# A change to a kernel

A Trainium2 kernel in raw Bass. Each change is traced through the code before it is run; then its result is given, and at the end why.

## The inputs

From the reference program:

~~~python
D_MODEL = 1024
BATCH = 1
SEQ = 512
DEPTH = 2
N_MIXERS = 2
PLE_DIM = 256
CONV_DIM = D_MODEL
CONV_WIDTH = 31
HEAD_DIM = 64
HEADS_PER_GROUP = 8
DILATION_GROUPS = ((128, 1), (512, 4), (2048, 16))
N_GROUPS = len(DILATION_GROUPS)
QKV_DIM = N_GROUPS * HEADS_PER_GROUP * HEAD_DIM
ATTN_OUT_DIM = HEADS_PER_GROUP * HEAD_DIM
BLOCK = 128
ROPE_THETA = 500000.0
ROT_DIM = HEAD_DIM // 4
EPS = 1e-6
NEG_INF = -1e30
N_CONV_LAYERS = (DEPTH + 1) // 2
N_ATTN_LAYERS = DEPTH // 2
OUT_SCALE = (2.0 * DEPTH) ** -0.5
PLE_SCALE = 0.5
DEPTH_2 = 1
CHUNK = 64
ATT_HEADS = 8
ATT_KV_HEADS = 2
ATT_HEAD_DIM = 64
IDX_HEADS = 8
IDX_HEAD_DIM = 64
TOPK_MAX = 256
Q_BLOCK = 128
MLSTM_HEADS = 4
MLSTM_QK_DIM = 64
MLSTM_V_DIM = 128
CONV_WIDTH_2 = 4
MIX_A = ATT_HEADS * ATT_HEAD_DIM
MIX_B = MLSTM_HEADS * MLSTM_V_DIM
D_FF = 2816
D_IN = sum(SPLIT_WIDTHS)
_drawn_inputs = setup_inputs
def setup_inputs(seed=0):
    out = dict(first_inputs(seed))
    for name, value in second_inputs(seed + 1).items():
        if name != "x":
            out[name + "_2"] = value
    return out
def setup_inputs(seed=0):
    import zlib
    import numpy as np
    out = dict(_drawn_inputs(seed))
    spreads = {}
    factors = {'norm_g': 7.191,
     'conv_dw_b': 5.406,
     'conv_ln_g': 8.0,
     'conv_ln_b': 8.0,
     'attn_q_norm': 8.0,
     'attn_k_norm': 8.0,
     'ple_norm_g': 33.731,
     'ffn1_norm_2': 5.276,
     'mix_norm_2': 3.849,
     'q_norm_2': 94.389,
     'k_norm_2': 92.637,
     'idx_k_norm_2': 112.232,
     'conv_b_2': 28.871,
     'b_i_2': 200.0,
     'b_f_2': 39.472,
     'm_head_norm_2': 64.0,
     'ffn2_norm_2': 23.702}
    for name, (base, spread) in spreads.items():
        noise = np.random.default_rng([zlib.crc32(name.encode()), seed]).standard_normal(out[name].shape)
        drawn = base * np.exp(spread * noise) if base else spread * noise
        out[name] = __import__('jax').numpy.asarray(drawn.astype(out[name].dtype))
    for name, factor in factors.items():
        out[name] = (out[name] * factor).astype(out[name].dtype)
    return out
~~~

## The kernel

This version passes the check below. Parts that the changes do not touch are left out, as marked.

~~~python
from collections import defaultdict
from contextlib import ExitStack, contextmanager
import numpy as np
import concourse.bass as bass
from concourse import mybir
P = 128
S = 512
D = 1024
KC = D // P
RING = 4
AHEAD = 3
EPS = 1e-6
# ... lines 13 to 43 left out
READS = (8, 8, 8, 8, 40, 4, 8, FF, 8, 28, 16, 4, 8, FF, 8)
TILES = (25, 4, 8, 8, 40, 4, 8, 2 * FF, 24, 28, 16, 4, 8, 2 * FF, 24)
TILES0 = [sum(TILES[:n]) for n in range(15)]
READ0 = [4 + sum(READS[:n]) for n in range(15)]
# ... lines 48 to 71 left out
    def up(self, sem, by=1):
# ... lines 73 to 76 left out
        before = dict(self.n)
# ... lines 78 to 90 left out
V_TILES = (7, 8, 9)
SUM_SLOT = {t + 1: n for n, t in enumerate(QK_TILES)}
V_SLOT = {t + 1: g for g, t in enumerate(V_TILES)}
# ... lines 94 to 115 left out
def build(nc, weights, x_in, ple_in, pos_in, params_in, consts_in, masks_in, out, spill):
    ctx = ExitStack()
    with ctx:
# ... lines 119 to 198 left out
        read_out = sem("read_out")
# ... lines 200 to 270 left out
        def begin(k, stage):
            k.n[tile_done], k.n[read_out] = TILES0[stage], READ0[stage]
# ... lines 273 to 276 left out
                if v and s not in (tile_done, read_out, "prep", "tile") and s not in landed + lo_landed:
# ... lines 278 to 357 left out
        def _(sp):
# ... lines 359 to 374 left out
            for m in range(KC):
                sp.wait_ge(read_out, READ0[LAST] + m + 1)
# ... lines 377 to 379 left out
        def _(pool):
# ... lines 381 to 412 left out
            for c in range(4):
                for j in range(SLOTS):
                    if j in QK_TILES:
# ... lines 416 to 418 left out
                        pool.wait_ge(read_out, READ0[4] + SLOTS * c + j + 1)
# ... lines 420 to 429 left out
        def _(act):
# ... lines 431 to 442 left out
                    act.wait_ge(tile_done, k.at("prep", 1 - RING))
# ... lines 444 to 448 left out
            def prep():
                prep_hi()
                prep_low()
            def prep_rates(tiles, **more):
                return {"prep": tiles, **{landed[s]: 4 * tiles for s in range(RING)}}
# ... lines 454 to 483 left out
            def new_x(m, n, hi, gain, made, order=None):
                act.wait_ge(made, k.up(made))
                if hi is not None:
                    for j in range(m, m + n):
                        dst, src = hi[:, j, :], X[:, j, :]
                        if order is not None:
                            dst, src = residues(dst), order(src)
                        act.activation(dst, src, ACT.Copy, scale=col(gain, j)).then_inc(split_hi, 1)
# ... lines 492 to 502 left out
            def ple(hi, gain, order=None):
# ... lines 504 to 506 left out
                for u in range(KC):
# ... lines 508 to 513 left out
                    new_x(u, 1, hi, gain, x_new, order)
            def adds_to_x(parts, hi, gain, squared=True, between=None, keep=False):
                for u in range(KC):
# ... lines 517 to 520 left out
                    if squared:
                        new_x(u, 1, hi, gain, read_out)
# ... lines 523 to 582 left out
                                   scale=col("taps", 32 * c + CONV_W - 1 - t)).then_inc(taps_begun, 1)
                copy(cv_yh[:, c % 2, PAD:PAD + S], cv_a[:, c % 2, :])
                act.activation(cv_yl[:, c % 2, PAD:PAD + S].bitcast(F32R), cv_a[:, c % 2, :], ACT.Copy, scale=-1.0)\
                    .then_inc(y_hi, 1)
                k.up(y_hi)
                prep()
                if c < KC - 1:
                    make_diag(c)
                prep()
                if c < KC - 1:
                    conv_gate(c + 1)
                    prep()
                if c in PLE_AT:
                    m = PLE_AT.index(c)
                    act.wait_ge(ple_loaded, 32)
                    copy(pl_hi[:, m, :], pl_raw[:, m, :])
                    act.activation(pl_lo[:, m, :].bitcast(F32R), pl_raw[:, m, :], ACT.Copy, scale=-1.0)\
                        .then_inc(ple_hi, 1)
                act.wait_ge(tile_done, CONV_DONE["g", c])
                act.activation(cv_G[:, c, :], ps[:, 4, :], ACT.Silu).then_inc(gate_out, 1)
                k.up(gate_out)
            prep()
            prep()
            k.up(y_done, KC)
            stage_end(act, "act", k, 0)
            begin(k, 1)
            def projected(t):
                act.wait_ge(tile_done, k.up(tile_done))
                for q in range(2):
                    at = 4 * (t % 2) + 2 * q
                    src = ps[:, 4 * (t == 2) + 2 * q:4 * (t == 2) + 2 * q + 2, :]
                    dst = pl_P0[:, at:at + 2, :] if t < 2 else (pl_half, pl_raw)[t - 2][:, 2 * q:2 * q + 2, :]
                    copy(dst, src).then_inc(read_out, 1)
                    k.up(read_out)
                if t >= 2:
                    act.wait_ge(read_out, k.at(read_out))
                    act.dma_start(spill[:, 4 * (t - 2):4 * (t - 2) + 4, :], (pl_half, pl_raw)[t - 2][:, :, :])\
                        .then_inc(spilled, 16)
            k.up(pe_out)
            logs()
            act.wait_ge(y_done, k.at(y_done))
            projected(0)
            for c in range(KC):
                act.wait_ge(n_done, k.up(n_done))
                square(cv_Y[:, c, :])
                if c == 3:
                    prep()
            guess(7, 1.0 / D, sq_used, KC)
            for c in range(KC + 1):
                if c < KC:
                    act.wait_ge(tmp_done, k.up(tmp_done))
                    act.activation(sq[:, c % 2, :], tmp[:, c % 2, :], ACT.Silu, bias=col("ln_b", c))\
                        .then_inc(act_out, 1)
                    k.up(act_out)
                if c:
                    split(H_hi[:, c - 1, :], src=cv_Y[:, c - 1, :])
                if c == 1:
                    projected(1)
# ... lines 641 to 647 stand in the diff
            begin(k, 2)
            def angles(u):
                if u == KC - 1:
                    act.wait_ge(angles_done, 2)
# ... lines 652 to 658 stand in the diff
            ple(H_hi, "norm_g1", by_residue)
            stage_end(act, "act", k, 3)
            begin(k, 4)
            act.wait_ge(spilled, 32)
            act.dma_start(at_mask[:, :, :], masks_in).then_inc(mask_loaded, 16)
            k.up(dve_out)
            normed = k.n[n_done]
            def exps(a, n):
                for u in pair_units(n):
                    act.wait_ge(m_done, UNITS * a + u + 1)
                    st, probs = at_st[:, u % 4, :], unit_home(a, u)
                    act.activation(probs, probs, ACT.Exp, bias=st[:, 1:2], accum_out=st[:, 2:3]).then_inc(e_done, 1)
            def turned_out(a, n):
                used = UNITS * a + 2 * n - 2 * (a == 3 and n > 0)
                if used:
                    act.wait_ge(o_done, used)
                for u in pair_units(n):
                    act.wait_ge(t_done, UNITS * a + u + 1)
                    turned = ps[:, turned_bank(u), :]
                    bands = turned[:, 0:2 * (P + HALF_BAND)].rearrange("p (h x) -> p h x", h=2)[:, :, 0:P]
                    home = turned_home(a, u)
                    copy(home[:, 0:NQ * HEAD].rearrange("p (b h q) -> p h b q", h=2, q=QB),
                         bands.rearrange("p h (b q) -> p h b q", q=QB))
                    copy(home[:, NQ * HEAD:PT_COLUMNS], turned[:, WINDOW:S]).then_inc(pt_done, 1)
            def values_out(pair, v):
                act.wait_ge(v_turned, GROUPS * pair + v + 1)
                copy(at_V[:, 3 * (pair % 2) + v, :], ps[:, 1, :]).then_inc(v_copied, 1)
            for c in range(4):
                a = c - 1
                for j in range(SLOTS):
                    if c == 0 and j == 0:
                        prep()
                        logs()
                        guess(4, 1.0 / D)
                    if j - 1 in SUM_SLOT:
                        k.up(sq_used)
                        guess_var()
                    if j == 9:
                        values_out(c, 0)
                        exps(c, 0)
                    if a >= 0:
                        if j < 2:
                            values_out(a, 1 + j)
                        if j in (0, 2, 4, 6):
                            turned_out(a, j // 2)
                        if j in (1, 3, 5):
                            exps(a, (j + 1) // 2)
                        if j == 8:
                            split(at_Yh[:, a, :], 0)
                    if c or j:
                        prep()
                    k.up(tile_done)
                    k.up(read_out)
                    if j == GATE_TILE:
                        act.wait_ge(read_out, k.at(read_out))
                        act.activation(at_SG[:, c % 2, :], at_SG[:, c % 2, :], ACT.Silu).then_inc(gated, 1)
                        k.up(gated)
                        logs()
                    elif j in V_TILES:
                        pass
                    else:
                        if j == 0 and c:
                            act.wait_ge(read_out, k.at(read_out, -1))
                        act.wait_ge(tile_done, k.at(tile_done))
                        raw = at_raw[:, 6 * (c % 2) + QK_TILES.index(j), :]
                        copy(raw, ps[:, slot_bank(j), :]).then_inc(read_out, 1)
                        act.wait_ge(read_out, k.at(read_out))
                        square(raw)
            values_out(3, 1)
            turned_out(3, 0)
            exps(3, 1)
            values_out(3, 2)
# ... lines 731 to 736 stand in the diff
            attention_over(k, unit=(m_done, e_done, t_done, pt_done, o_done), chunk=(n_done,))
            stage_end(act, "act", k, 4)
            begin(k, 5)
# ... lines 740 to 746 stand in the diff
            stage_end(act, "act", k, 6)
            begin(k, 7)
            ffn_up()
            stage_end(act, "act", k, 7)
            begin(k, 8)
            act.wait_ge(restored, 16)
            adds_to_x(3, H_hi, "mix", keep=True)
            stage_end(act, "act", k, 8)
            begin(k, 9)
            prep()
            logs()
            guess(4, 1.0 / D)
            prep()
            for c in range(KC):
                split(N_hi[:, c, :], c % 2)
                if c == 3:
                    prep()
            prep()
            k.up(tile_done, RAW_TILES)
            k.up(read_out, RAW_TILES)
            def exps(u):
                n = P * (SPARSE_UNITS[u][2] + 1)
                act.wait_ge(m_done, k.up(m_done))
                act.activation(ds_P[:, u % 2, 0:n], ds_P[:, u % 2, 0:n], ACT.Exp, bias=ds_st[:, u, 1:2],
                               accum_out=ds_st[:, u, 2:3]).then_inc(e_done, 1)
                k.up(e_done)
            for t in range(13):
                if t == 2:
                    act.wait_ge(small_turned, 1)
                    act.activation(IW[:, :, 0:8], ps[:, 4, :].rearrange("p (b r) -> p b r", r=P)[:, :, 0:8],
                                   ACT.Copy, scale=(HEAD ** -0.5) * (8 ** -0.5)).then_inc(small_copied, 1)
                if t == 2:
                    act.wait_ge(conv_done, t - 1)
                    act.activation(ml_U[:, t - 2, :], ml_h[:, :], ACT.Silu).then_inc(xc_done, 1)
                if t == 6:
                    act.wait_ge(gates_in, 1)
                    logs()
                    link(act.activation(ml_m[0:MH, :], ml_g[:, 1, :], ACT.Abs))
                    link(act.activation(ml_m[0:MH, :], ml_m[0:MH, :], ACT.Exp, scale=-1.0))
                    act.activation(ml_m[0:MH, :], ml_m[0:MH, :], ACT.Ln, bias=1.0).then_inc(logs_done, 1)
                if t == IDX_TILE + 2:
                    guess(4, 1.0 / HEAD, sq_used)
                if t == 10:
                    act.wait_ge(small_turned, 2)
                    copy(ml_cT[:, :, 0:4], ps[:, 4, 0:16].rearrange("p (b h) -> p b h", h=4)).then_inc(small_copied, 1)
                if t == 12:
                    act.wait_ge(v_turned, V0 + 1)
                    copy(ml_U[:, 4, :], ps[:, 5, :]).then_inc(v_copied, 1)
                if t > RAW_TILES:
                    prep()
                if t >= 10:
                    n = P * (t - 8)
                    for h in range(8):
                        act.wait_ge(pe_out, k.up(pe_out))
                        if h >= 2 or t > 10:
                            act.wait_ge(dve_out, k.up(dve_out))
                        act.activation(ds_P[:, h % 2, 0:n], ps[:, 6 + h % 2, 0:n], ACT.Relu).then_inc(act_out, 1)
# ... lines 804 to 914 left out
            begin(k, 11)
            for m in range(4):
                act.activation(gate_a(2 * m, 2), gate_a(2 * m, 2), ACT.Sigmoid).then_inc(gated, 1)
                k.up(gated)
            for m in range(4):
                prep()
                act.wait_ge(tmp_done, k.up(tmp_done))
                copy(m_hi[:, 2 * m:2 * m + 2, :], mb[:, 2 * m:2 * m + 2, :]).then_inc(split_hi, 1)
                k.up(split_hi)
                if m == 1:
                    act.dma_start(X[:, 4:8, :], spill[:, 4:8, :]).then_inc(x_back, 16)
            stage_end(act, "act", k, 11)
            begin(k, 12)
            adds_to_x(1, H_hi, "ffn2")
            stage_end(act, "act", k, 12)
            begin(k, 13)
            ffn_up()
            stage_end(act, "act", k, 13)
            begin(k, 14)
            adds_to_x(3, None, None, squared=False)
            stage_end(act, "act", k, 14)
        @block.vector
        def _(dve):
            k = Counts()
            k.up(x_summed)
            def link(instr):
                instr.then_inc(dve_chain, 1)
                dve.wait_ge(dve_chain, k.up(dve_chain))
            def prep():
                k.up("prep")
            def prep_rates(tiles):
                return {"prep": tiles}
            def newton(bank, scale, to, made=None, times=1):
                k.up(x_totalled if made is None else made, times)
                dve.wait_ge(ln_done, k.up(ln_done))
                link(dve.tensor_scalar(var[:, :], ps[:, bank, :], scale, EPS, ALU.mult, ALU.add))
                dve.wait_ge(r0_done, k.up(r0_done))
                refine(to)
            def refine(to):
                link(dve.tensor_tensor(to[:, :], r0[:, :], r0[:, :], ALU.mult))
                link(dve.scalar_tensor_tensor(to[:, :], to[:, :], -0.5, var[:, :], ALU.mult, ALU.mult))
                dve.scalar_tensor_tensor(to[:, :], to[:, :], 1.5, r0[:, :], ALU.add, ALU.mult).then_inc(rs_done, 1)
                dve.wait_ge(rs_done, k.up(rs_done))
            def head_var(bank):
                dve.wait_ge(sq_used, k.up(sq_used))
                dve.scalar_tensor_tensor(var[:, :], ps[:, bank, :], 1.0 / HEAD, ex[:, :], ALU.mult, ALU.add)\
                    .then_inc(var_done, 1)
                dve.wait_ge(var_done, k.up(var_done))
            def head_newton():
                dve.wait_ge(r0_done, k.up(r0_done))
                refine(rs)
            def sum_x(n=1):
                dve.wait_ge(x_squared, k.up(x_squared))
                for j in range(n):
                    src = r0[:, :] if n == 1 else sq[:, j, :]
                    instr = dve.tensor_tensor(var[:, :], var[:, :], src, ALU.add)
                    if j < n - 1:
# ... lines 972 to 978 stand in the diff
                        dst, src, high = lo[:, j, :], X[:, j, :], hi[:, j, :].bitcast(F32)
                        if order is not None:
                            dst, src, high = residues(dst), order(src), residues(high)
# ... lines 982 to 988 stand in the diff
                dve.wait_ge(made, k.up(made))
            def split(dst, src, hi):
                dve.wait_ge(split_hi, k.up(split_hi))
                dve.tensor_tensor(dst, src, hi.bitcast(F32), ALU.subtract).then_inc(split_lo, 1)
                k.up(split_lo)
            def normed(gain, hi=H_hi, lo=H_lo, between=()):
                for c in range(KC + 1):
                    if c < KC:
                        if c >= 2:
                            dve.wait_ge(split_lo, k.at(split_lo))
                        dve.scalar_tensor_tensor(tmp[:, c % 2, :], X[:, c, :], col(gain, c), rx[:, :], ALU.mult,
                                                 ALU.mult).then_inc(tmp_done, 1)
                        k.up(tmp_done)
                    if c:
                        split(lo[:, c - 1, :], tmp[:, (c - 1) % 2, :], hi[:, c - 1, :])
                    if c in between:
                        between[c]()
            def ple(pl_P, hi, lo, gain, order=None):
                prep()
                newton(4, 1.0 / D, rx)
                link(dve.memset(var[:, :], 0.0))
                for u in range(KC):
                    if u:
                        prep()
                    v = u % 2
                    dve.wait_ge(tile_done, k.up(tile_done))
                    dve.tensor_tensor(tmp[:, v, :], ps[:, bank_of(k.n["prep"] - AHEAD - 1), :], rx[:, :], ALU.mult)\
# ... lines 1016 to 1025 stand in the diff
                    link(dve.memset(var[:, :], 0.0))
                def aside(u):
                    for _ in range(parts):
                        prep()
                    if u and squared:
                        split_x(u - 1, 1, hi, lo, gain)
                    if between is not None:
                        between(u)
                for u in range(KC):
                    bank = bank_of(k.n["prep"] - AHEAD) if parts == 1 else u % 4
                    if u < len(moved):
                        bank += moved[u]
                    first = parts == 1 and u < KC - 1
                    if not first:
                        aside(u)
                    dve.wait_ge(tile_done, k.up(tile_done, parts))
                    add_x(u, 1, ps[:, bank:bank + 1, :], scale, read_out)
                    if first:
                        aside(u)
                if squared:
                    split_x(KC - 1, 1, hi, lo, gain)
            def ffn_up():
                newton(4, 1.0 / D, rx)
                with k.repeat(dve, FF // 2, {scaled: 2, read_out: 2, tmp_done: 2, gated: 2, split_hi: 2, split_lo: 2,
                                             tile_done: 4, **prep_rates(4)}) as i:
                    for j in range(2):
                        prep()
                        dve.wait_ge(tile_done, k.up(tile_done))
                        dve.tensor_tensor(sq[:, j, :], ps[:, bank_of(k.n["prep"] - AHEAD - 1), :], rx[:, :],
                                          ALU.mult).then_inc(scaled, 1)
                        k.up(scaled)
                        prep()
                        dve.wait_ge(tile_done, k.up(tile_done))
                        dve.tensor_tensor(tmp[:, j, :], ps[:, bank_of(k.n["prep"] - AHEAD - 1), :], rx[:, :],
                                          ALU.mult).then_inc(read_out, 1)
                        dve.wait_ge(read_out, k.up(read_out))
                        dve.wait_ge(gated, k.up(gated))
                        dve.tensor_tensor(tmp[:, j, :], sq[:, j, :], tmp[:, j, :], ALU.mult).then_inc(tmp_done, 1)
                        k.up(tmp_done)
                        split(chunk(mid_lo, 2 * i + j), tmp[:, j:j + 1, :], chunk(mid_hi, 2 * i + j))
            for _ in range(4):
                dve.drain().then_inc(read_out, 1)
            dve.drain().then_inc(x_summed, 1)
            begin(k, 0)
            for y in (cv_yh, cv_yl):
                dve.memset(y[:, :, 0:PAD].bitcast(F32), 0.0)
            dve.memset(ones, 1.0).then_inc(ones_made, 1)
            for q, t in ((0, cv_a), (1, cv_acc)):
                dve.wait_ge(x_loaded[q], 16)
                x = X[:, 2 * q:2 * q + 2, :]
                link(dve.tensor_tensor(t[:, :, :], x, x, ALU.mult))
                dve.tensor_tensor(t[:, 0, :], t[:, 0, :], t[:, 1, :], ALU.add).then_inc(first_summed, 1)
            prep()
            prep()
            dve.wait_ge(par_loaded, 16)
            newton(7, 1.0 / D, rx, first_totalled)
            normed("norm_g0")
            prep()
# ... lines 1084 to 1110 left out
                        dve.wait_ge(taps_begun, 2 * c + n + 1)
                        continue
                    w = col("taps", 32 * c + CONV_W - 1 - t)
                    acc = running_sums(c)[:, n % 2, t:S]
                    if n > 3:
                        dve.wait_ge(dve_chain, k.at(dve_chain, -1))
                    dve.scalar_tensor_tensor(acc, a[:, 0:S - t], w, acc, ALU.mult, ALU.add).then_inc(dve_chain, 1)
                    k.up(dve_chain)
            add_sums(KC - 1)
            add_diag(KC - 1)
            for _ in range(TILES[0] + AHEAD - 1 - k.n["prep"]):
                prep()
            k.up(gate_out, KC)
            stage_end(dve, "dve", k, 0)
            begin(k, 1)
            dve.wait_ge(pe_out, k.up(pe_out))
            for c in range(KC):
                dve.scalar_tensor_tensor(cv_Y[:, c, :], ps[:, 6, :], -1.0 / D, cv_Y[:, c, :], ALU.mult, ALU.add)\
                    .then_inc(n_done, 1)
                k.up(n_done)
                if c in (3, 6):
                    prep()
            prep()
            newton(7, 1.0 / D, rs, sq_used, KC)
            for c in range(KC + 2):
                if c < KC:
                    dve.scalar_tensor_tensor(tmp[:, c % 2, :], cv_Y[:, c, :], col("ln_g", c), rs[:, :], ALU.mult,
                                             ALU.mult).then_inc(tmp_done, 1)
                    k.up(tmp_done)
                if 0 <= c - 1 < KC:
                    dve.wait_ge(act_out, k.up(act_out))
                    dve.tensor_tensor(cv_Y[:, c - 1, :], sq[:, (c - 1) % 2, :], cv_G[:, c - 1, :], ALU.mult)\
                        .then_inc(tmp_done, 1)
                    k.up(tmp_done)
                if c >= 2:
                    split(H_lo[:, c - 2, :], cv_Y[:, c - 2, :], H_hi[:, c - 2, :])
                if c == 3:
                    prep()
            k.up(read_out, 8)
            stage_end(dve, "dve", k, 1)
            begin(k, 2)
            def angles(u):
                ang, n, part = rp[:, 1, :], rp[:, 2, :], rp[:, 3, :]
                if u == 1:
                    dve.wait_ge(pos_loaded, 16)
                    link(dve.tensor_copy(residues(part), by_residue(rp[:, 0, :].bitcast(I32))))
                    link(dve.tensor_scalar(ang, part, col("inv_freq"), None, ALU.mult))
                if u in (2, 4):
                    dst, turn = ((at_C[:, :], 0.0), (rp[:, 4, :], 0.25))[u == 4]
                    link(dve.tensor_scalar(n, ang, 1.0 / (2 * np.pi), turn, ALU.mult, ALU.add))
                    link(dve.tensor_scalar(n, n, ROUND, None, ALU.add))
                    link(dve.tensor_scalar(n, n, ROUND, None, ALU.subtract))
                    link(dve.scalar_tensor_tensor(dst, n, -TURN[0], ang, ALU.mult, ALU.add))
                if u in (3, 5):
                    dst, shift = ((at_C[:, :], 0.0), (rp[:, 4, :], float(np.pi / 2)))[u == 5]
                    link(dve.tensor_scalar(dst, dst, shift, None, ALU.add))
                    for turn_part in TURN[1:]:
# ... lines 1168 to 1173 stand in the diff
            ple(pl_P0, H_hi, H_lo, "norm_g1", by_residue)
            stage_end(dve, "dve", k, 3)
            begin(k, 4)
            dve.wait_ge(spilled, 32)
            dve.wait_ge(angles_used, 2)
            dve.memset(at_pair[:, :, :], 0.0)
            for j in range(2):
                link(dve.tensor_tensor(at_st[:, 0, j:j + 1], col(("q_pair", "k_pair")[j]), col("turn"), ALU.mult))
            dve.tensor_scalar(at_T[:, 0, :], at_C[:, :], col("k_norm"), None, ALU.mult)
            dve.tensor_scalar(at_T[:, 1, :], at_S[:, :], at_st[:, 0, 1:2], None, ALU.mult)
            link(dve.tensor_scalar(at_C[:, :], at_C[:, :], col("q_norm"), None, ALU.mult))
            link(dve.tensor_scalar(at_S[:, :], at_S[:, :], at_st[:, 0, 0:1], None, ALU.mult))
            dve.drain().then_inc(dve_out, 1)
            k.up(dve_out)
            def gate(a):
                dve.wait_ge(o_done, UNITS * (a + 1))
                dve.wait_ge(gated, silus + a + 1)
                dve.tensor_tensor(by_residue(tmp[:, 0, :]), residues(ps[:, 6, :]), residues(at_SG[:, a % 2, :]),
                                  ALU.mult)\
                    .then_inc(tmp_done, 1)
                k.up(tmp_done)
                split(at_Yl[:, a, :], tmp[:, 0, :], at_Yh[:, a, :])
            def masked_pair(a, n):
                if a == 0 and n == 0:
                    dve.wait_ge(mask_loaded, 16)
                dve.wait_ge(s_done, PAIRS * a + n + 1)
                for u in pair_units(n):
                    st = at_st[:, u % 4, :]
                    link(dve.tensor_tensor_reduce(
                        out=unit_home(a, u), in0=ps[:, score_bank(a, u), :], in1=at_mask[:, unit_rows(u)[1], :],
                        scale=HEAD ** -0.5, scalar=TAKEN, op0=ALU.add, op1=ALU.max, accum_out=st[:, 0:1]))
                    dve.tensor_scalar(st[:, 1:2], st[:, 0:1], -1.0, None, ALU.mult).then_inc(m_done, 1)
            def normal_pair(a, n):
                for u in pair_units(n):
                    st, probs = at_st[:, u % 4, :], unit_home(a, u)
                    dve.wait_ge(e_done, UNITS * a + u + 1)
                    link(dve.reciprocal(st[:, 3:4], st[:, 2:3]))
                    dve.tensor_scalar(probs, probs, st[:, 3:4], None, ALU.mult).then_inc(p_done, 1)
            silus = k.n[gated]
            k.up(gated, 4)
            for c in range(4):
                a = c - 1
                for j in range(SLOTS):
                    pair = (c, 0) if j == 9 else (a, (j + 1) // 2) if a >= 0 and j in (1, 3, 5) else None
                    if j - 1 in SUM_SLOT:
                        head_var(1)
                    if pair is not None:
                        masked_pair(*pair)
                    prep()
                    if c == 0 and j == 0:
                        newton(4, 1.0 / D, rx)
                        link(dve.tensor_scalar(ex[:, :], var[:, :], EPS, None, ALU.mult))
                    if j - 1 in SUM_SLOT:
                        head_newton()
                    if pair is not None:
                        normal_pair(*pair)
                    if j - 1 in SUM_SLOT:
# ... lines 1231 to 1264 left out
            for m in range(4):
                if m == 3:
                    split_x(4, 2, G_hi, G_lo, "ple_g1")
# ... lines 1268 to 1271 left out
                if m:
                    split_x(6 if m == 3 else 2 * m - 2, 2, G_hi, G_lo, "ple_g1")
# ... lines 1274 to 1388 left out
            for s_ in range(15):
# ... lines 1390 to 1422 left out
                if s_ - 1 in HEAD_SUMS:
                    kind, m = HEAD_SUMS[s_ - 1]
                    head_newton()
                    if kind == "c":
                        src, gain = dsa_chunk(m)
                        dve.scalar_tensor_tensor(src, src, col(gain), rs[:, :], ALU.mult, ALU.mult)\
# ... lines 1429 to 1501 left out
        def _(pe):
# ... lines 1503 to 1523 left out
            def two_tiles(banks, hi, lo, arriving, order, first_done=None):
# ... lines 1525 to 1527 left out
                for which, b in order:
# ... lines 1529 to 1533 left out
                    for q, (w, x) in enumerate(((wh, hi), (wh, lo), (wl, hi))):
# ... lines 1535 to 1568 left out
            def blocks(hi, lo, n=KC, at=0, first=0):
                return [(first + b, hi[:, at + b, :], lo[:, at + b, :]) for b in range(n)]
            def single(hi, lo, arriving=None, least=0, between=None):
                pe.wait_ge(read_out, max(least, k.at(read_out, -3)))
                tile([(bank_of(k.n["tile"]), True, True, blocks(hi, lo))], arriving, between=between)
                k.up(read_out)
            def pair(hi, lo, arriving=None):
                pe.wait_ge(read_out, k.at(read_out, -1))
                for n in range(2):
                    tile([(bank_of(k.n["tile"]), True, True, blocks(hi, lo))], None if n else arriving)
# ... lines 1579 to 1593 left out
            def ple(hi, lo, late, filling, least=(0,) * KC):
                pe.wait_ge(read_out, max(least[1], k.at(read_out, -2)))
                two_tiles([bank_of(k.n["tile"] + n) for n in range(2)], hi, lo, arrivals(), held_back(late, filling), norm)
                k.up(read_out, 2)
                for u in range(2, KC):
                    single(hi, lo, None, least[u])
# ... lines 1600 to 1610 left out
            def up():
# ... lines 1612 to 1618 left out
                with k.repeat(pe, FF // 2 - 1, {"tile": 4, read_out: 2, **{lo: 16 for lo in lo_landed}}):
# ... lines 1620 to 1640 left out
            for c in range(KC):
                if c + 1 < KC:
                    a = 2 * ((c + 1) % 2)
                    if c:
                        pe.wait_ge(read_out, READ0[0] + c)
# ... lines 1646 to 1675 left out
            project(0, 0, READ0[1])
# ... lines 1677 to 1689 left out
            project(1, 0, READ0[1] + 2)
            pe.wait_ge(rs_done, k.at(rs_done))
            project(2, 4, READ0[1])
            project(3, 0, READ0[1] + 4)
            stage_end(pe, "pe", k, 1)
            begin(k, 2)
            pe.wait_ge(read_out, READ0[1] + 6)
            two_tiles((4, 5), H_hi, H_lo, arrivals(), by_turns())
            k.up(read_out, 2)
            for u in range(2, KC):
                single(H_hi, H_lo, None, READ0[2] if u < 6 else 0)
# ... lines 1701 to 1740 left out
                mm.then_inc(s_done, 1)
            def two_values(a, first):
                if first == 0:
                    pe.wait_ge(v_copied, GROUPS * (a + 1))
                    if a:
                        pe.wait_ge(split_lo, gated_out + a)
                pe.wait_ge(pt_done, UNITS * a + first + 2)
                r = unit_rows(first)[1]
                for b in (4, 5, 0, 1, 2, 3):
                    for u in (first, first + 1):
                        rows = unit_rows(u)[0]
                        g, v = (0, b) if b < 4 else (b - 3, r)
                        q0, q1 = BAND[b]
                        mm = pe.matmul(ps[rows, 6, r * P + q0:r * P + q1],
                                       at_V[:, 3 * (a % 2) + g, v * P + rows.start:v * P + rows.stop],
                                       turned_home(a, u)[:, BAND_AT[b]:BAND_AT[b] + q1 - q0], start=b == 4, stop=b == 3,
                                       skip_group_check=True)
                        if b == 3:
                            mm.then_inc(o_done, 1)
            def turn_probs(a, u):
                pe.wait_ge(p_done, UNITS * a + u + 1)
                probs = unit_home(a, u)
                for n, b in enumerate((1, 0, 2, 3)):
                    mm = pe.transpose(ps[:, turned_bank(u), n * P:(n + 1) * P], probs[:, b * P:(b + 1) * P], ident)
                mm.then_inc(t_done, 1)
            def turn_pair(a, n):
                if UNITS * a + 2 * n:
                    pe.wait_ge(pt_done, UNITS * a + 2 * n)
                for u in pair_units(n):
                    turn_probs(a, u)
            def turn_values(c, g):
                pe.wait_ge(read_out, k.at(read_out, 0 if (c, g) == (3, 2) else -1))
                if g == 0:
                    pe.wait_ge(var_done, len(QK_TILES) * (c + 1))
                else:
                    pe.wait_ge(v_copied, GROUPS * c + g)
                for b in range(NQ):
                    v = value_rows(c, g)
                    mm = pe.transpose(ps[:, 1, b * P:(b + 1) * P], v[:, b * P:(b + 1) * P], ident)
                mm.then_inc(v_turned, 1)
            def first_projection(n, pairs):
                s = (k.n["tile"] + n // 2) % RING
                for b in pairs:
                    at = (4 * (n % 2) + b) * P
                    wh, wl = w_hi[:, s, at:at + P], w_lo[:, s, at:at + P].bitcast(F32R)
                    for q, (w, x) in enumerate(((wh, at_Yh), (wh, at_Yl), (wl, at_Yh))):
                        mm = pe.matmul(ps[:, n, :], w, x[:, b, :], start=b == 0 and q == 0, stop=b == 3 and q == 2,
                                       skip_group_check=True)
                return mm
            for c in range(4):
                a = c - 1
                for j in range(SLOTS):
                    first = c == 0 and j == 0
                    pe.wait_ge(read_out, k.at(read_out, -1))
                    tile([(slot_bank(j), True, True, blocks(H_hi, H_lo))], arrivals() if first else None)
                    k.up(read_out)
                    if first:
                        pe.wait_ge(x_summed, k.at(x_summed))
# ... lines 1799 to 1804 stand in the diff
                        if c == 3:
                            pair_scores(3, 1)
                        turn_pair(c, 0)
                    if a >= 0:
                        if j in (0, 2, 4):
                            pair_scores(a, 1 + j // 2)
                        if j in (1, 3, 5):
                            two_values(a, j - 1)
                            turn_pair(a, (j + 1) // 2)
                        if j == 6:
# ... lines 1815 to 1822 stand in the diff
                            pe.wait_ge(var_done, n)
                        if j == 1 and c:
                            pe.wait_ge(v_copied, GROUPS * c)
                        sum_squares(0, 1, 1, head_ones)
            pe.wait_ge(read_out, k.at(read_out, -1))
            for n in range(2):
                s = (k.n["tile"] + n) % RING
                pe.wait_ge(lo_landed[s], k.n[lo_landed[s]] + 16)
            first_projection(0, range(3))
            turn_values(3, 2)
            pair_scores(3, 2)
            two_values(3, 0)
            turn_pair(3, 1)
            pair_scores(3, 3)
            first_projection(1, range(3))
            turn_pair(3, 2)
            two_values(3, 2)
            turn_pair(3, 3)
            two_values(3, 4)
            two_values(3, 6)
            attention_over(k, unit=(m_done, p_done, t_done, pt_done, o_done), pair=(s_done,), chunk=(r0_done, rs_done, n_done, var_done))
            k.up(split_lo, 4)
            stage_end(pe, "pe", k, 4)
            begin(k, 5)
            for n in (2, 3):
                first_projection(n, range(3))
            pe.wait_ge(split_lo, k.at(split_lo))
            for n in range(4):
                mm = first_projection(n, (3,))
                if n % 2:
                    mm.then_inc(tile_done, 1)
            for _ in range(2):
                k.up(lo_landed[k.n["tile"] % RING], 16)
                k.up("tile")
                k.up(read_out)
            for m in range(2, 4):
                pe.wait_ge(read_out, k.at(read_out, -1))
                tile([(2 * (m % 2) + n, True, True, blocks(at_Yh, at_Yl, n=4, first=4 * n)) for n in range(2)])
                k.up(read_out)
            squared(4)
            k.up(split_lo, KC)
            stage_end(pe, "pe", k, 5)
            begin(k, 6)
            ple(G_hi, G_lo, 4, 4, [READ0[6] - 1] * 2 + [READ0[6]] * 2 + [0] * 4)
            stage_end(pe, "pe", k, 6)
            begin(k, 7)
            up()
            stage_end(pe, "pe", k, 7)
            begin(k, 8)
            down(READ0[8], bank_of(TILES0[8] - 2))
            squared()
            k.up(split_lo, KC)
            stage_end(pe, "pe", k, 8)
            begin(k, 9)
            def turn_values(h, bank):
                pe.wait_ge(read_out, k.at(read_out, -1))
                if h:
                    pe.wait_ge(v_copied, V0 + h)
                for b in range(NQ):
                    mm = pe.transpose(ps[:, bank, b * P:(b + 1) * P], ml_U[:, 4 + h, b * P:(b + 1) * P], ident)
                mm.then_inc(v_turned, 1)
# ... lines 1884 to 1900 left out
            for t in range(13):
                if t == RAW_TILES:
                    k.up(split_lo, KC)
                if t < RAW_TILES:
                    single(H_hi, H_lo, None if t else arrivals(), READ0[9] - 3 + bank_of(k.n["tile"]))
                elif t == RAW_TILES:
                    pe.wait_ge(read_out, max(READ0[9] - 3 + bank_of(k.n["tile"]), k.at(read_out, -2)))
# ... lines 1908 to 1939 left out
                if t >= 11:
                    turn_values(t - 11, 5)
# ... lines 1942 to 1952 left out
            for s_ in range(15):
# ... lines 1954 to 1961 left out
                if s_ < 2:
                    turn_values(2 + s_, 7)
# ... lines 1964 to 2061 left out
            pe.wait_ge(read_out, max(READ0[12] - 1, k.at(read_out, -2)))
            two_tiles([bank_of(k.n["tile"] + n) for n in range(2)], m_hi, m_lo, arrivals(2), held_back(2, 4))
            k.up(read_out, 2)
            for u in range(2, KC):
                single(m_hi, m_lo, None, READ0[12] - 1 if u < 4 else 0)
# ... lines 2067 to 2073 left out
            down(READ0[14], bank_of(TILES0[14] - 2))
# ... lines 2075 to 2204 left out
    which, key_res, key_l = (v.reshape(1, 1, WINDOW) for v in np.meshgrid(np.arange(2), np.arange(4), np.arange(QB), indexing="ij"))
# ... lines 2206 to 2218 left out
~~~

## The check

Each version is built for the chip and then run in the instruction-level simulator with its race detector on. The run must end, and the outputs must be finite and agree with the reference within bounds. A version can fail by a data race, a semaphore race, a deadlock, NaN or inf, wrong values, a read of memory that it has not written, or a refusal by the build. The simulator fills memory that was never written with NaN and refuses most reads of bytes that still belong to an earlier tile. The race detector takes semaphore waits and drains, with what follows from them, as order. Queue order serves between TensorE's matmuls and transposes, except in the row-tile case below; on another engine it does not order a compute instruction's write after an earlier compute instruction's read, whatever the distance. It also counts as data races, when nothing orders them, two engines on one PSUM bank and 32-partition quadrant, reads included; two matmuls from different row tiles of one tiling mode into one bank and quadrant; and two Pool instructions in which different Q7 cores both read or both write the same 16 partitions, the cores being counted from each operand's start partition. A wait on an engine's compute instruction covers its earlier compute instructions. Most reads of SBUF or PSUM bytes last written under another tensor's name are refused, padding included.

## Change 1, to the kernel above

~~~diff
--- before.py
+++ after.py
@@ -641,7 +641,9 @@
                     prep()
                 if c == 4:
                     projected(2)
-                if c == 7:
+                if c == 5:
+                    prep()
+                if c == KC:
                     projected(3)
                     act.dma_start(rp[:, 0, :].bitcast(I32), pos_in.to_broadcast([P, S])).then_inc(pos_loaded, 16)
             stage_end(act, "act", k, 1)
@@ -652,7 +654,6 @@
                     act.activation(at_S[:, :], at_C[:, :], ACT.Sin).then_inc(angles_used, 1)
                     act.wait_ge(angles_used, 1)
                     act.activation(at_C[:, :], rp[:, 4, :], ACT.Sin).then_inc(angles_used, 1)
-            prep()
             adds_to_x(1, G_hi, "ple_g0", between=angles)
             stage_end(act, "act", k, 2)
             begin(k, 3)
@@ -731,6 +732,7 @@
             exps(3, 2)
             turned_out(3, 1)
             exps(3, 3)
+            prep()
             turned_out(3, 2)
             turned_out(3, 3)
             split(at_Yh[:, 3, :], 0)
@@ -740,7 +742,8 @@
             act.dma_start(pl_P1[:, :, :], spill).then_inc(restored, 16)
             for m in range(4):
                 new_x(2 * m, 2, G_hi, "ple_g1", read_out)
-                prep()
+                if m < 3:
+                    prep()
             stage_end(act, "act", k, 5)
             begin(k, 6)
             ple(H_hi, "ffn1")
@@ -972,7 +975,7 @@
                         link(instr)
                 instr.then_inc(x_summed, 1)
                 dve.wait_ge(x_summed, k.up(x_summed))
-            def split_x(m, n, hi, lo, gain, order=None):
+            def split_x(m, n, hi, lo, gain, order=None, summed=True):
                 if hi is not None:
                     for j in range(m, m + n):
                         dve.wait_ge(split_hi, k.up(split_hi))
@@ -982,7 +985,8 @@
                         dve.scalar_tensor_tensor(dst, src, col(gain, j), high, ALU.mult, ALU.subtract)\
                             .then_inc(split_lo, 1)
                         k.up(split_lo)
-                sum_x(n)
+                if summed:
+                    sum_x(n)
             def add_x(m, n, src, scale, made):
                 dve.scalar_tensor_tensor(X[:, m:m + n, :], src, scale, X[:, m:m + n, :], ALU.mult, ALU.add)\
                     .then_inc(made, 1)
@@ -1016,10 +1020,11 @@
                         .then_inc(read_out, 1)
                     k.up(read_out)
                     if u:
-                        split_x(u - 1, 1, hi, lo, gain, order)
+                        split_x(u - 1, 1, hi, lo, gain, order, summed=u < KC - 1)
                     dve.wait_ge(gated, k.up(gated))
                     link(dve.tensor_tensor(tmp[:, v, :], sq[:, v, :], pl_P[:, u, :], ALU.mult))
                     add_x(u, 1, tmp[:, v:v + 1, :], 1.0, x_new)
+                sum_x()
                 split_x(KC - 1, 1, hi, lo, gain, order)
             def adds_to_x(parts, scale, hi, lo, gain, squared=True, between=None, moved=()):
                 if squared:
@@ -1168,6 +1173,7 @@
                         link(dve.scalar_tensor_tensor(dst, n, -turn_part, dst, ALU.mult, ALU.add))
                     dve.tensor_scalar(dst, dst, PI, -PI, ALU.min, ALU.max).then_inc(angles_done, 1)
             prep()
+            dve.wait_ge(read_out, READ0[2])
             adds_to_x(1, 1.0, G_hi, G_lo, "ple_g0", between=angles, moved=(4, 4))
             stage_end(dve, "dve", k, 2)
             begin(k, 3)
@@ -1799,6 +1805,8 @@
                         pe.matmul(residues(ps[:, 4, :]), ones, by_residue(var[:, :]), start=True, stop=True)\
                             .then_inc(x_totalled, 1)
                         k.up(x_totalled)
+                    if j in V_SLOT:
+                        turn_values(c, V_SLOT[j])
                     if j == 8:
                         pair_scores(c, 0)
                     if j == 9:
@@ -1815,8 +1823,6 @@
                             two_values(a, 2 * PAIRS - 2)
                         if j == 0:
                             turn_values(a, 2)
-                    if j in V_SLOT:
-                        turn_values(c, V_SLOT[j])
                     if j in SUM_SLOT:
                         n = len(QK_TILES) * c + SUM_SLOT[j]
                         if n:
~~~

### Trace

1. The hunks in order.
- ACT stage 1: a `prep()` is added at c == 5; `projected(3)` and the `pos_in` DMA to `rp` move from c == 7 to c == KC (banks 0-3, `pl_raw`, `read_out`, `spilled`, `pos_loaded`).
- ACT stage 2: the leading `prep()` goes.
- ACT stage 4 tail: a `prep()` is added between `exps(3, 3)` and `turned_out(3, 2)`.
- ACT stage 5: `prep()` runs only for m < 3.
- DVE `split_x`: new flag `summed`, gating `sum_x(n)`.
- DVE `ple`: the sum for chunk 6 moves after the last `add_x` (`var`, `r0`, `x_squared`, `x_summed`).
- DVE stage 2: new `dve.wait_ge(read_out, READ0[2])`.
- PE stage 4: `turn_values(c, V_SLOT[j])` moves ahead of `pair_scores` and `turn_pair` (bank 1, `v_turned`).

2. Constants. TILES0 = 0, 25, 29, 37, 45, 85, 89. READ0[1] = 4 + 8 = 12 and READ0[2] = 20. `projected` increments `read_out` twice per call, so the four calls bring it to 14, 16, 18 and 20.

3. Added prep at c == 5. The printed wait is `act.wait_ge(tile_done, k.at("prep", 1 - RING))`, the prep count minus 3. Before the change, stage 1 preps at c == 3 of the first loop and at c == 1, with the third at the head of stage 2. The third now comes earlier; the total before `adds_to_x` is unchanged. That total should be 32 (DVE has 27 + 4 + 1), so the third prep has count 31 and waits for `tile_done` 28. Could it wait on work that needs ACT further on? Tile_done 28 is `project(2, 4, READ0[1])`, already awaited by `projected(2)` at c == 4. Even 29 would be `project(3, 0, READ0[1] + 4)`, which needs `read_out` 16, reached by `projected(1)` at c == 1. No cycle.

4. `projected(3)` after the last split. At c == KC the `if c:` branch first issues `split(H_hi[:, 7, :])`, so PE can finish its first stage-2 tiles while ACT still has banks 0-3 to copy. Do stage-2 tiles overwrite those banks? PE waits `READ0[1] + 6` = 18 and uses `(4, 5)`, the banks of projected(2), whose reads are the increments up to 18. `single(..., READ0[2] if u < 6 else 0)` waits for 20 before later tiles; u = 6 waits `k.at(read_out, -3)` = 26 - 3 = 23. The banks are safe if counts 19 and 20 really come from ACT.

5. Who else can raise `read_out` to 19? DVE's stage-2 `add_x(..., read_out)` at u = 0 could follow PE's first tiles before ACT's copies finish, which would be a semaphore race and let PE write unread banks. The new `dve.wait_ge(read_out, READ0[2])` sits before `adds_to_x`, so DVE adds nothing until 20. ACT's own `act.wait_ge(read_out, k.at(read_out))` before the spill DMA is therefore met by its own increments only. PE's wait at 18 is also unambiguous.

6. Does the new DVE wait hang? `projected(3)` needs `tile_done` 29 and ACT having split chunk 7. That split needs DVE's last stage-1 `tmp_done`, issued before stage 2. DVE then waits and ACT proceeds. `angles(1)` waits `pos_loaded`; the DMA is issued by ACT before stage 2. The `rp` write is only later than before, and its reader still waits 16.

7. Prep at the end of stage 4. Stage 4 has 40 preps for 40 tiles. With a lead of 3 (32 - 29, kept through stages 2 and 3, each eight tiles), the count is 88 at that point, so the wait is `tile_done` 85. Would this need stage-5 tiles, which come only after `two_values(3, 6)` and thus after `turned_out(3, 2)` and `(3, 3)`? A wait of 86 would be a deadlock. 85 is the last loop tile, c = 3, j = 9 (index 84), issued before `turn_pair(3, 1)` onward, and ACT has already passed exps that depend on later PE work. The slot 88 % 4 = 0 held index 84, which is finished, while tiles 85 and 86 that PE's `first_projection` reads lie in slots 1 and 2. The exact ACT lead lies partly in left-out lines; a lead of 2 would only weaken the wait.

8. Stage 5. Old preps had counts 88 to 91; now 89 to 91 run at m = 0, 1, 2, waiting 86, 87, 88. `new_x(2 * m, 2, G_hi, "ple_g1", read_out)` comes first and already needs the add of tile m, hence `tile_done` 86 + m. These waits add nothing, and the count ends at 92 as before.

9. `ple` sums on DVE. Trips u = 1..6 sum chunks 0..5; u = 7 calls `split_x(6, ..., summed=False)`; after the loop `sum_x()` takes chunk 6 and `split_x(7)` takes chunk 7. Eight sums, so `x_summed` and `x_squared` counts agree. Is `r0` overwritten by the square of chunk 7 before chunk 6 is added? ACT's square must await `x_summed`; its lines are left out, but DVE's starting `x_summed` increment fits a wait before each square. Then the square of 7 awaits the sum of 6, which DVE runs before waiting on `split_hi` of 7.

10. Could that order hang? DVE at u = 7 waits `gated`. ACT reaches that gate after new_x(6), whose square needs the sum of 5, performed in DVE trip 6. ACT's new_x(7) does `split_hi` first and needs x_new from `add_x(7)`, now before the sum. No printed line closes a loop. `var` remains ordered by `dve.wait_ge(x_summed, ...)`; the add writes `X[:, 7]`, not `var` or `r0`.

11. `turn_values` on PE. V_SLOT is {8: 0, 9: 1, 10: 2}; only j = 8 and 9 occur in the loop. At j = 8 it waits for the read of tile 7 and `var_done` for all six sums, whose matmuls and DVE reads are over. DVE trip 7 and its sums do not need `s_done` of `pair_scores(c, 0)`, which DVE consumes at j == 9. No cycle.

12. At j = 9, `turn_values(c, 1)` needs the read of tile 8 (DVE trip 8) and `v_copied` 3c + 1. ACT calls `values_out(c, 0)` before `exps(c, 0)` at j == 9, needing only the `v_turned` from j = 8. The following `turn_pair(c, 0)` needs `p_done` from `normal_pair(c, 0)`, after those steps. For c = 3, could `pair_scores(3, 1)` share bank 1? Earlier it preceded an unguarded write of bank 1 by `turn_values(3, 1)`, before DVE's read of its scores, so those scores have other banks. Bank 1 itself is guarded by `v_copied` and `var_done`.

13. Weighing: every moved piece keeps its counts. The riskiest new access is ACT's late read of banks 0-3 beside stage 2; it is closed by `dve.wait_ge(read_out, READ0[2])` with PE's waits of 18 and 20. The remaining doubt is in the unseen ACT lines on prep lead and x squares, where a deadlock would be the likeliest failure. The forecast is a pass.

Verdict before the run: it passes the check (chance of passing: 86 in 100).

### Result

The version passed the check. It also gave the right result on a Trainium2 chip.

## Why change 1 passed

A near version failed with a semaphore race:

~~~text
SemaphoreRace: DVE (I-3963) increments semaphore 125:read_out from 20 to 21 and is not ordered after Activation (I-1268)'s wait for it >= 20, which can be met by Activation (I-1265) (incremented it to 19), Activation (I-1266) (incremented it to 20) and also by Activation (I-1265) (incremented it to 19) and this update: on hardware the wait may pass after either.
~~~

From that version to this one:

~~~diff
--- before.py
+++ after.py
@@ -1174,4 +1174,5 @@
                     dve.tensor_scalar(dst, dst, PI, -PI, ALU.min, ALU.max).then_inc(angles_done, 1)
             prep()
+            dve.wait_ge(read_out, READ0[2])
             adds_to_x(1, 1.0, G_hi, G_lo, "ple_g0", between=angles, moved=(4, 4))
             stage_end(dve, "dve", k, 2)
~~~

The change moves `projected(3)` from `c == 7` to `c == KC`. In the kernel before the change, it ran ahead of the split of `H_hi[:, 7, :]`. PE's first stage-2 tile, and so DVE's first add, came after ACT's last two `read_out` increments and after its wait for them. Now that split is issued first, so PE can finish a stage-2 tile in banks `(4, 5)`, and DVE can do its first `add_x(..., read_out)`, while ACT is still copying banks 0-3.

ACT's own `act.wait_ge(read_out, k.at(read_out))` asks for 20 before the spill DMA. READ0[2] is 4 + 8 + 8 = 20, and the four `projected` calls raise the count from 12 to 14, 16, 18 and 20. In the near version the wait for 20 could be met by I-1265 together with DVE's increment I-3963, without I-1266, as the message says. The spill could then start before the last copy was done (likely, not run).

The only differing line, `dve.wait_ge(read_out, READ0[2])`, holds DVE until both ACT increments have landed, so nothing but ACT's copies can meet the wait. It also keeps PE's waits for 20 honest. It cannot hang: ACT's copies need `tile_done` 29 and, ahead of them on ACT, the split of chunk 7, and neither waits for anything in DVE's stage 2. The rule comes from the message.

The trace in hindsight. Steps 4 and 5 decided it: they found that the split, now ahead of the copies, lets PE and DVE go on too soon, and that the new DVE wait for 20 closes this. The near version's message confirms exactly that race. The result settles, for the simulator, the doubts left open in steps 7 and 9: the prep lead and the square of chunk 7 against `r0`. Steps 3 and 7 rested on prep counts partly in left-out lines, step 9 on ACT's unseen square code, and step 12 on an inference about the score banks. The chip run also gave the right result.

To carry over. When copies that raise a shared semaphore move behind the instruction that releases the next stage, check whether another engine's first increment there can stand in for a copy's, and look for a wait on that engine for the full count.
